# A change to a kernel

A Trainium2 kernel in Tile. Each change is traced through the code before it is run; then its result is given, and at the end why.

## The inputs

From the reference program:

~~~python
D_MODEL = 2048
BATCH = 1
SEQ = 256
DEPTH = 1
GRID_W = 64
HEAD_DIM = 128
N_HEADS = D_MODEL // HEAD_DIM
N_HEADS_NA = N_HEADS // 4
N_HEADS_DIL = N_HEADS - N_HEADS_NA
W_NA = N_HEADS_NA * HEAD_DIM
W_DIL = N_HEADS_DIL * HEAD_DIM
NA_ROWS = 8
NA_COLS = 16
NA_QCOLS = 16
NA_KCOLS = NA_QCOLS + NA_COLS
DIL_PAIRS = ((128, 1), (512, 4), (2048, 16))
D_FF = 5632
PLE_DIM = 256
ROPE_THETA = 10000.0
EPS = 1e-6
NEG = -1e30
kernel_name = "hymba_style_na_dilated_macaron_encoder"
_drawn_inputs = setup_inputs
def setup_inputs(seed: int = 0) -> dict:
    key = jax.random.key(seed)
    ks = jax.random.split(key, 24)
    D = D_MODEL
    f32 = jnp.float32
    def nrm(k, shape, scale):
        return jax.random.normal(k, shape, f32) * scale
    def gain(k):
        return 1.0 + 0.05 * jax.random.normal(k, (DEPTH, D), f32)
    return {
        "x": nrm(ks[0], (BATCH, SEQ, D), 1.0),
        "p": nrm(ks[1], (DEPTH, BATCH, SEQ, PLE_DIM), 1.0),
        "ffn1_pre_g": gain(ks[2]),
        "ffn1_w_gate": nrm(ks[3], (DEPTH, D, D_FF), D ** -0.5),
        "ffn1_w_up": nrm(ks[4], (DEPTH, D, D_FF), D ** -0.5),
        "ffn1_w_down": nrm(ks[5], (DEPTH, D_FF, D), D_FF ** -0.5),
        "ffn1_post_g": gain(ks[6]),
        "mix_pre_g": gain(ks[7]),
        "w_qkv": nrm(ks[8], (DEPTH, D, 3 * D), D ** -0.5),
        "na_rpb": nrm(ks[9], (DEPTH, N_HEADS_NA, 2 * NA_ROWS - 1, 2 * NA_COLS - 1), 0.1),
        "out_g": gain(ks[10]),
        "w_o": nrm(ks[11], (DEPTH, D, D), D ** -0.5),
        "mix_post_g": gain(ks[12]),
        "ffn2_pre_g": gain(ks[13]),
        "ffn2_w_gate": nrm(ks[14], (DEPTH, D, D_FF), D ** -0.5),
        "ffn2_w_up": nrm(ks[15], (DEPTH, D, D_FF), D ** -0.5),
        "ffn2_w_down": nrm(ks[16], (DEPTH, D_FF, D), D_FF ** -0.5),
        "ffn2_post_g": gain(ks[17]),
        "ple_pre_g": gain(ks[18]),
        "w_ple_gate": nrm(ks[19], (DEPTH, D, D), D ** -0.5),
        "w_ple_proj": nrm(ks[20], (DEPTH, PLE_DIM, D), PLE_DIM ** -0.5),
        "ple_post_g": gain(ks[21]),
    }
def setup_inputs(seed=0):
    import zlib
    import numpy as np
    out = dict(_drawn_inputs(seed))
    spreads = {}
    factors = {'ffn2_pre_g': 2.84, 'ffn2_post_g': 4.12, 'ple_pre_g': 18.896, 'ple_post_g': 3.03}
    for name, (base, spread) in spreads.items():
        noise = np.random.default_rng([zlib.crc32(name.encode()), seed]).standard_normal(out[name].shape)
        drawn = base * np.exp(spread * noise) if base else spread * noise
        out[name] = __import__('jax').numpy.asarray(drawn.astype(out[name].dtype))
    for name, factor in factors.items():
        out[name] = (out[name] * factor).astype(out[name].dtype)
    return out
~~~

## The kernel

This version passes the check below.

~~~python
from contextlib import ExitStack
import concourse.bass as bass
import concourse.tile as tile
from concourse import mybir
from concourse.masks import make_identity
from concourse._compat import with_exitstack
F32 = mybir.dt.float32
F32R = mybir.dt.float32r
AF = mybir.ActivationFunctionType
ALU = mybir.AluOpType
AX = mybir.AxisListType
PSUM = bass.MemoryType.PSUM
P = 128
D = 2048
S = 256
NT = S // P
DFF = 5632
PLE = 256
HD = 128
GW = 64
NB = 512
KB = NB // P
EPS = 1e-6
SUPER = 8
MID = 3
BIG = 3.0e38
@with_exitstack
def encoder_layer(ctx: ExitStack, tc: tile.TileContext, a: dict, out: bass.AP):
    nc = tc.nc
    const = ctx.enter_context(tc.tile_pool(name="const", bufs=1))
    resid = ctx.enter_context(tc.tile_pool(name="resid", bufs=1))
    acts = ctx.enter_context(tc.tile_pool(name="acts", bufs=1))
    wpool = ctx.enter_context(tc.tile_pool(name="wpool", bufs=3))
    work = ctx.enter_context(tc.tile_pool(name="work", bufs=2))
    small = ctx.enter_context(tc.tile_pool(name="small", bufs=4))
    ps_acc = ctx.enter_context(tc.tile_pool(name="ps_acc", bufs=4, space=PSUM))
    ps_tr = ctx.enter_context(tc.tile_pool(name="ps_tr", bufs=2, space=PSUM))
    ps_o = ctx.enter_context(tc.tile_pool(name="ps_o", bufs=2, space=PSUM))
    ident = const.tile([P, P], F32, name="ident")
    make_identity(nc, ident)
    mhalf = const.tile([P, 16], F32, name="mhalf")
    nc.gpsimd.memset(mhalf, -0.5)
    nc.scalar.activation(mhalf[:, 15:], mhalf[:, :1], AF.Copy, scale=mhalf[:, :1])
    def load_rows(w, r0, n, c0, pool=wpool, bufs=3):
        raw = pool.tile([P, 4, NB], F32, name="raw", bufs=bufs)
        rows_ = w[r0 : r0 + n * P, c0 : c0 + NB]
        raw_loads.append(nc.sync.dma_start(raw[:, :n], rows_.rearrange("(k p) n -> p k n", p=P)))
        return raw
    def split(raw):
        n = raw.shape[1]
        wh = wpool.tile([P, 2, NB], F32R, name="wh", bufs=6)
        wl = wpool.tile([P, 2, NB], F32R, name="wl", bufs=6)
        splits[:] = [
            nc.scalar.copy(wh[:, :n], raw),
            nc.vector.tensor_tensor(wl[:, :n], raw, wh[:, :n].bitcast(F32), op=ALU.subtract),
        ]
        return [(wh[:, i], wl[:, i]) for i in range(n)]
    def load_parts(w, r0, nk, c0):
        parts = []
        for k0 in range(0, nk, 4):
            n = min(4, nk - k0)
            raw = load_rows(w, r0 + k0 * P, n, c0)
            for j in range(0, n, 2):
                parts += split(raw[:, j : min(j + 2, n)])
        return parts
    def mac(acc, xs, parts, first=False, last=False, low_last=False):
        if low_last:
            for i, ((xh, xl), (wh, wl)) in enumerate(zip(xs, parts)):
                nc.tensor.matmul(acc, xh, wh, start=first and i == 0, stop=False)
                nc.tensor.matmul(acc, xh, wl, start=False, stop=False)
            for i, ((xh, xl), (wh, wl)) in enumerate(zip(xs, parts)):
                nc.tensor.matmul(acc, xl, wh, start=False, stop=last and i == len(parts) - 1)
            return
        for i, ((xh, xl), (wh, wl)) in enumerate(zip(xs, parts)):
            lead, tail = first and i == 0, last and i == len(parts) - 1
            nc.tensor.matmul(acc, xh, wh, start=lead, stop=False, skip_group_check=True)
            nc.tensor.matmul(acc, xl, wh, start=False, stop=False, skip_group_check=True)
            nc.tensor.matmul(acc, xh, wl, start=False, stop=tail, skip_group_check=True)
    def of_tile(lhs, t):
        tok = slice(t * P, (t + 1) * P)
        return [(hi[:, tok], lo[:, tok]) for hi, lo in lhs]
    later, raw_loads, splits, ffn_pool, sums_pool = [], [], [], [None], [None]
    def product(
        acc, lhs, w, r0, c0, first=True, last=True, steps=None, ahead=None, mid=None, jobs=True, low_last=False
    ):
        nk = len(lhs)
        s0 = 0
        for n in steps or [nk % SUPER] * (nk % SUPER > 0) + [SUPER] * (nk // SUPER):
            if ahead is not None:
                ahead(s0)
            parts = load_parts(w, r0 + s0 * P, n, c0)
            for t in range(NT):
                xs = of_tile(lhs[s0 : s0 + n], t)
                lead, tail = first and s0 == 0, last and s0 + n == nk
                cut = n - MID if mid is not None and t == NT - 1 and s0 + n == nk else 0
                if cut > 0:
                    mac(acc[t], xs[:cut], parts[:cut], first=lead)
                    lead = False
                if mid is not None and t == NT - 1 and s0 + n == nk:
                    mid()
                cut = max(cut, 0)
                mac(acc[t], xs[cut:], parts[cut:], first=lead, last=tail, low_last=low_last)
            s0 += n
            if jobs:
                run_later()
    def halves(lhs, a_, b_):
        n = len(lhs) // 2
        for r0 in (0, n):
            for acc, w, c0 in (a_, b_):
                product(
                    acc, lhs[r0 : r0 + n], w, r0 * P, c0, first=r0 == 0, last=r0 > 0, steps=[KB, KB],
                    low_last=True,
                )
    def run_later():
        for job in later:
            job()
        later.clear()
    def pair_product(lhs, sums, wa, ca, wb, cb, fill):
        k1, k2 = slice(0, KB), slice(KB, 2 * KB)
        a11, a12, a22 = of_tile(lhs[k1], 0), of_tile(lhs[k2], 0), of_tile(lhs[k2], 1)
        s1, s2, s3, s4 = sums
        def bank(name):
            return ps_acc.tile([P, NB], F32, name=f"pair_{name}", tag="acc")
        def kept(name, x):
            t = ffn_pool[0].tile([P, NB], F32, name=name, tag="part", bufs=4)
            nc.scalar.copy(t, x)
            return t
        def blocks(w, k, c):
            raw = ffn_pool[0].tile([P, KB, NB], F32, name="raw_b", bufs=4)
            rows_ = w[k * P : (k + KB) * P, c : c + NB]
            raw_loads.append(nc.sync.dma_start(raw, rows_.rearrange("(k p) n -> p k n", p=P)))
            return raw
        def split4(raw):
            return split(raw[:, :2]) + split(raw[:, 2:])
        def add(out_, x, y, op=ALU.add):
            nc.vector.tensor_tensor(out_, x, y, op=op)
        def rest(w, k, c, accs_, last=False):
            parts = load_parts(w, k * P, KB, c)
            for t, acc, lead in accs_:
                mac(acc, of_tile(lhs[k : k + KB], t), parts, first=lead, last=last)
        ra1, rb1 = blocks(wa, 0, ca), blocks(wb, 0, cb)
        rb2 = blocks(wb, KB, cb)
        g1, u0 = bank("g1"), bank("u0")
        mac(g1, a11, split4(ra1), first=True, last=True)
        g0_ = kept("g0_s", g1)
        add(ra1, ra1, rb1)
        mac(u0, s1, split4(ra1), first=True, last=True)
        u1_ = kept("u1_s", u0)
        run_later()
        add(ra1, ra1, rb2)
        mac(g1, s2, split4(ra1), last=True)
        u0_ = kept("u0_s", g1)
        fill()
        u1 = bank("u1")
        rest(wb, 2 * KB, cb, [(1, u1, True), (0, u0, False)])
        mac(u0, s4, split4(rb2))
        add(rb2, rb1, rb2)
        ra2 = blocks(wa, KB, ca)
        fill()
        rest(wb, 3 * KB, cb, [(1, u1, False), (0, u0, False)], last=True)
        add(u0_, u0, u0_, ALU.subtract)
        mac(g1, s3, split4(rb2), last=True)
        add(u1_, u1_, g1, ALU.subtract)
        add(u1_, u1, u1_)
        fill()
        g0 = bank("g0")
        mac(g0, a12, split4(ra2), first=True)
        add(ra1, ra1, ra2)
        mac(g1, a22, split4(ra1))
        fill()
        for k in (2 * KB, 3 * KB):
            rest(wa, k, ca, [(0, g0, False), (1, g1, False)], last=k == 3 * KB)
        assert len(lhs) == 4 * KB
        add(g0_, g0, g0_)
        return (g0_, g1), (u0_, u1_)
    def accs(name):
        return [ps_acc.tile([P, NB], F32, name=f"{name}{t}", tag="acc") for t in range(NT)]
    def gain(pool, g, c0, name, tag, bufs):
        t = pool.tile([P, NB], F32, name=name, tag=tag, bufs=bufs)
        nc.sync.dma_start(t, bass.AP(tensor=g.tensor, offset=g.offset + c0, ap=[[0, P], [1, NB]]))
        return t
    def rsqrt_mean(v, n, scale):
        m = small.tile([P, 1], F32, name="m")
        r = small.tile([P, 1], F32, name="r", bufs=30)
        c = scale * scale
        nc.vector.tensor_reduce(m, v, axis=AX.X, op=ALU.add)
        nc.vector.tensor_scalar(m, m, c / n, c * EPS, op0=ALU.mult, op1=ALU.add)
        nc.gpsimd.tensor_tensor(r, m, mhalf[:, :1], op=ALU.pow)
        return r
    def squares(x, acc_col):
        sq = work.tile([P, NB], F32, name="sq", tag="sq")
        nc.scalar.activation(sq, x, AF.Square, accum_out=acc_col)
    def transposed_split(x, hi, lo, t, g=None, pool=work, tag="sq", bufs=2):
        tr = ps_tr.tile([P, KB, P], F32, name="tr", tag="tr")
        for k in range(KB):
            nc.tensor.transpose(tr[:, k], x[:, k * P : (k + 1) * P], ident)
        tok = slice(t * P, (t + 1) * P)
        if g is not None:
            y = pool.tile([P, KB, P], F32, name="y_g", tag=tag, bufs=bufs)
            nc.vector.tensor_tensor(y, tr, g.unsqueeze(2).broadcast_to([P, KB, P]), op=ALU.mult)
            tr = y
        nc.scalar.copy(hi[:, :, tok], tr)
        nc.vector.tensor_tensor(lo[:, :, tok], tr, hi[:, :, tok].bitcast(F32), op=ALU.subtract)
        return tr
    def token_sums(*parts):
        n_all = sum(p_[0].shape[1] for p_ in parts)
        hi, lo = (
            sums_pool[0].tile([P, 2, 2, n_all, P], F32R, name=f"sums_{x}", tag=f"sums_{x}", bufs=1) for x in "hl"
        )
        k0 = 0
        for a11, a12, a21, a22 in parts:
            n = a11.shape[1]
            y = [work.tile([P, 2, 2, P], F32, name="y_s", tag="sq")[:, :, :n] for _ in range(2)]
            nc.vector.tensor_tensor(y[0][:, 0], a21, a22, op=ALU.subtract)
            nc.vector.tensor_tensor(y[0][:, 1], y[0][:, 0], a11, op=ALU.subtract)
            nc.vector.tensor_tensor(y[1][:, 0], a11, a21, op=ALU.subtract)
            nc.vector.tensor_tensor(y[1][:, 1], a12, y[0][:, 1], op=ALU.add)
            for i in range(2):
                hi_, lo_ = (x[:, i, :, k0 : k0 + n] for x in (hi, lo))
                nc.scalar.copy(hi_, y[i])
                nc.vector.tensor_tensor(lo_, y[i], hi_.bitcast(F32), op=ALU.subtract)
            k0 += n
        return [
            [(hi[:, i, j, k], lo[:, i, j, k]) for k in range(n_all)]
            for i in range(2)
            for j in range(2)
        ]
    def new_split(pool, name, bufs):
        hi = pool.tile([P, KB, S], F32R, name=f"{name}_h", tag=f"{name}_h", bufs=bufs)
        lo = pool.tile([P, KB, S], F32R, name=f"{name}_l", tag=f"{name}_l", bufs=bufs)
        return hi, lo
    def rows(blocks):
        return [(hi[:, k], lo[:, k]) for hi, lo in blocks for k in range(KB)]
    h = resid.tile([P, NT, D], F32, name="h")
    row_g = const.tile([P, 5, D // P], F32, name="row_g")
    nc.sync.dma_start(row_g, a["row_gT"].rearrange("p (i k) -> p i k", i=5))
    xT = a["xT"].rearrange("(k p) s -> p k s", p=P)
    x_blocks = [new_split(acts, "u", D // NB) for _ in range(D // NB)]
    x_first = []
    def load_x(k):
        if k % 2:
            return
        hi, lo = (u[:, k % KB : k % KB + 2] for u in x_blocks[k // KB])
        if k < 2 * KB:
            xb = ffn_pool[0].tile([P, 2, S], F32, name="xb", tag="part", bufs=4)
        else:
            xb = ffn_pool[0].tile([P, 2, S], F32, name="xb", tag="gs", bufs=2)
        nc.sync.dma_start(xb, xT[:, k : k + 2])
        for i in range(2):
            g = row_g[:, 0, k + i : k + i + 1]
            nc.scalar.activation(hi[:, i], xb[:, i], AF.Copy, scale=g)
            nc.vector.scalar_tensor_tensor(
                lo[:, i], xb[:, i], g, hi[:, i].bitcast(F32), op0=ALU.mult, op1=ALU.subtract
            )
        if k < 2 * KB:
            x_first.append(xb)
    def load_h(k):
        t = k // KB - 1
        if not 0 <= t < NT:
            return
        with tc.issue_after(raw_loads[-1].ins):
            nc.sync.dma_start(h[:, t], a["x"][t * P : (t + 1) * P])
    def prenorm_factor(t):
        ss = small.tile([P, D // NB], F32, name="ssh")
        for b in range(D // NB):
            squares(h[:, t, b * NB : (b + 1) * NB], ss[:, b : b + 1])
        return rsqrt_mean(ss, D, 1.0)
    last_f = {}
    def residual(fg, ssf, scale, blocks, rs, g, sums=None, y_pool=None):
        blocks += [new_split(acts, "u", D // NB) for _ in range(D // NB)]
        r, y0 = [], []
        for b0 in range(0, D // NB, 2):
            for t in range(NT):
                if b0 == 0:
                    r.append(rsqrt_mean(ssf[t], D, scale))
                for b in range(b0, b0 + 2):
                    cols = slice(b * NB, (b + 1) * NB)
                    fg_t = last_f.pop(t) if b == D // NB - 1 and t in last_f else fg[:, t, cols]
                    nc.vector.scalar_tensor_tensor(
                        h[:, t, cols], fg_t, r[t], h[:, t, cols], op0=ALU.mult, op1=ALU.add
                    )
                    y = transposed_split(
                        h[:, t, cols], *blocks[b], t, g[:, b * KB : (b + 1) * KB],
                        **(dict(pool=y_pool, tag="y0", bufs=4) if b < 2 and y_pool is not None else {}),
                    )
                    if b < 2:
                        y0.append(y)
                yield
        if sums is not None:
            later.append(
                lambda: sums.extend(token_sums(*([y[:, i : i + 2] for y in y0] for i in (0, 2))))
            )
        later.append(lambda: rs.extend(prenorm_factor(t) for t in range(NT)))
    def square_sums():
        return [small.tile([P, D // NB], F32, name="ssf") for _ in range(NT)]
    def swiglu(pool, f, ssf, res, blocks, rs, sums, w_gate, w_up, w_down, g_post):
        lhs = rows(blocks)
        ffn_pool[0] = pool
        f0 = 0
        def gated(x, t):
            y = pool.tile([P, NB], F32, name="gs", bufs=2)
            nc.scalar.activation(y, x, AF.Silu, scale=rs[t])
            return y
        def down_out(nb, b, t, acc, gp=None):
            f_t = f[:, t, b * NB : (b + 1) * NB]
            if nb == 0:
                nc.scalar.copy(f_t, acc)
            else:
                nc.vector.tensor_tensor(f_t, f_t, acc, op=ALU.add)
            if gp is not None:
                squares(f_t, ssf[t][:, b : b + 1])
                fg = f_t
                if b == D // NB - 1:
                    fg = last_f[t] = pool.tile([P, NB], F32, name="fg", tag="gs", bufs=2)
                nc.vector.tensor_tensor(fg, f_t, gp, op=ALU.mult)
        def down(nb, b, hid):
            acc = [ps_o.tile([P, NB], F32, name=f"down{t}", tag="o") for t in range(NT)]
            parts = load_parts(w_down, nb * NB, KB, b * NB)
            for t in range(NT):
                mac(acc[t], of_tile(rows([hid]), t), parts, first=True, last=True)
                down_out(nb, b, t, acc[t])
        nbs, waiting = DFF // NB, []
        def fill():
            if waiting and (job := waiting.pop(0)) is not None:
                job()
        for nb in range(nbs):
            c0 = nb * NB
            if True:
                if nb > 0:
                    gate, up = pair_product(lhs, sums, w_gate, c0, w_up, c0, fill)
                    gs = [gated(gate[t], t) for t in range(NT)]
                else:
                    gate, up = accs("gate"), accs("up")
                    if rs is None:
                        steps = [1, 1, 2, 4, 4, 4]
                        def ahead_gate(k):
                            for j in range(k, k + (4 if k >= KB else 1)):
                                load_x(j)
                        def ahead_up(k):
                            load_h(k)
                            if k == KB:
                                with tc.issue_after(splits[0].ins), tc.issue_after(splits[1].ins):
                                    for i, x in enumerate(x_first):
                                        g = row_g[:, 0, 2 * i : 2 * i + 2].unsqueeze(2).broadcast_to([P, 2, S])
                                        nc.vector.tensor_tensor(x, x, g, op=ALU.mult)
                                    half = [slice(t * P, (t + 1) * P) for t in range(NT)]
                                    sums[:] = token_sums(
                                        *([x[:, :, h_] for h_ in half for x in x_first[i::2]] for i in (0, 1))
                                    )
                        product(gate, lhs, w_gate, 0, c0, steps=steps, ahead=ahead_gate)
                        product(up, lhs, w_up, 0, c0, steps=[4] * 4, ahead=ahead_up)
                        rs = [prenorm_factor(t) for t in range(NT)]
                        gs = [gated(gate[t], t) for t in range(NT)]
                    else:
                        halves(lhs, (gate, w_gate, c0), (up, w_up, c0))
                        gs = [gated(gate[t], t) for t in range(NT)]
                hid = new_split(pool, "hid", 2)
                for t in range(NT):
                    y = up[t] if nb > 0 else pool.tile([P, NB], F32, name="hm", tag="part", bufs=4)
                    nc.vector.scalar_tensor_tensor(y, up[t], rs[t], gs[t], op0=ALU.mult, op1=ALU.mult)
                    later.append(lambda y=y, s_=hid, t=t: transposed_split(y, *s_, t))
            if nb < nbs - 1:
                waiting = [lambda b=b, nb=nb, h_=hid: down(nb, b, h_) for b in range(D // NB)]
                if nb == nbs - 2:
                    waiting[1:1], waiting[3:3] = [None], [None]
        for job in waiting:
            job()
        run_later()
        for b in range(D // NB):
            gp = gain(pool, g_post, b * NB, "g_post", "part", 4)
            acc = accs("down")
            def mid():
                down_out(nb, b, 0, acc[0], gp)
                if b == D // NB - 1:
                    next(res)
            product(acc, rows([hid]), w_down, nb * NB, b * NB, mid=mid)
            down_out(nb, b, 1, acc[1], gp)
    with tc.tile_pool(name="ffn1", bufs=2) as pool:
        f = pool.tile([P, NT, D], F32, name="f", bufs=1)
        sums_pool[0] = pool
        ssf, u_blocks, u_rs = square_sums(), [], []
        res = residual(f, ssf, 2.0, u_blocks, u_rs, row_g[:, 1])
        swiglu(
            pool, f, ssf, res, x_blocks, None, [],
            a["ffn1_w_gate"], a["ffn1_w_up"], a["ffn1_w_down"], a["ffn1_post_g"],
        )
        list(res)
    rs = u_rs
    mix = ctx.enter_context(ExitStack())
    pool = mix.enter_context(tc.tile_pool(name="mix", bufs=1))
    with ExitStack() as att:
        mconst = att.enter_context(tc.tile_pool(name="mconst", bufs=1))
        attn = att.enter_context(tc.tile_pool(name="attn", bufs=1))
        dil_bias = mconst.tile([P, NT, S], F32, name="dil_bias")
        nc.sync.dma_start(dil_bias, a["dil_bias"].rearrange("(t p) k -> p t k", p=P))
        na_mask = attn.tile([P, NT, S], F32, name="na_mask", tag="y", bufs=2)
        nc.sync.dma_start(na_mask, a["na_mask"].rearrange("(t p) k -> p t k", p=P))
        na_bias = [
            pool.tile([P, KB, S], F32, name="na_bias", tag=f"hid_{x}", bufs=4) for x in "hl"
        ]
        for t in range(NT):
            nc.sync.dma_start(na_bias[t], a["na_bias"][t * P : (t + 1) * P].rearrange("p (h k) -> p h k", h=KB))
            mask = na_mask[:, t].unsqueeze(1).broadcast_to([P, KB, S])
            nc.vector.tensor_tensor(na_bias[t], na_bias[t], mask, op=ALU.add)
        rope = mconst.tile([P, NT, 2, HD], F32, name="rope")
        nc.sync.dma_start(rope, a["rope"].rearrange("(t p) c d -> p t c d", p=P))
        lhs = rows(u_blocks)
        rq = []
        def query_factor():
            for t in range(NT):
                r = small.tile([P, 1], F32, name="rq", bufs=2)
                nc.vector.tensor_scalar(r, rs[t], HD**-0.5, 0.0, op0=ALU.mult, op1=ALU.add)
                rq.append(r)
        later.append(query_factor)
        def heads_transposed(acc, fac, rotate, name):
            hi, lo = (attn.tile([P, KB, S], F32R, name=f"{name}_{x}") for x in "hl")
            def turn(y, t):
                tr = ps_tr.tile([P, KB, P], F32, name="tr", tag="tr")
                for k in range(KB):
                    nc.tensor.transpose(tr[:, k], y[:, k].rearrange("p a d -> p (a d)"), ident)
                tok = slice(t * P, (t + 1) * P)
                nc.scalar.copy(hi[:, :, tok], tr)
                nc.vector.tensor_tensor(lo[:, :, tok], tr, hi[:, :, tok].bitcast(F32), op=ALU.subtract)
            for t in range(NT):
                y = attn.tile([P, KB, 2, HD // 2], F32, name="y", tag="y", bufs=2)
                src = acc[t].rearrange("p (h a d) -> p h a d", a=2, d=HD // 2)
                if rotate:
                    z = work.tile([P, KB, 2, HD // 2], F32, name="z", tag="sq")
                    cos = rope[:, t, 0].unsqueeze(1).broadcast_to([P, KB, HD])
                    nsin = rope[:, t, 1, : HD // 2].unsqueeze(1).broadcast_to([P, KB, HD // 2])
                    sin = rope[:, t, 1, HD // 2 :].unsqueeze(1).broadcast_to([P, KB, HD // 2])
                    nc.vector.scalar_tensor_tensor(
                        y.rearrange("p h a d -> p h (a d)"), acc[t].rearrange("p (h d) -> p h d", d=HD),
                        fac[t], cos, op0=ALU.mult, op1=ALU.mult,
                    )
                    nc.vector.scalar_tensor_tensor(
                        z[:, :, 0], src[:, :, 1], fac[t], nsin, op0=ALU.mult, op1=ALU.mult
                    )
                    nc.vector.scalar_tensor_tensor(
                        z[:, :, 1], src[:, :, 0], fac[t], sin, op0=ALU.mult, op1=ALU.mult
                    )
                    nc.vector.tensor_tensor(y, y, z, op=ALU.add)
                else:
                    nc.scalar.activation(y, src, AF.Copy, scale=fac[t])
                later.append(lambda y=y, t=t: turn(y, t))
            return hi, lo
        def attend(qT, kT, v, bias, o_split, g):
            for t in range(NT):
                tok = slice(t * P, (t + 1) * P)
                o = ps_o.tile([P, KB, HD], F32, name="o", tag="o")
                den = small.tile([P, KB], F32, name="den")
                for h0 in range(0, KB, 2):
                    sc = ps_tr.tile([P, 2, S], F32, name="sc", tag="tr")
                    pr = attn.tile([P, 2, S], F32, name="pr", bufs=2)
                    for j in range(2):
                        hh = h0 + j
                        for i, (x, y) in enumerate(((0, 0), (1, 0), (0, 1))):
                            nc.tensor.matmul(
                                sc[:, j], qT[x][:, hh, tok], kT[y][:, hh], start=i == 0, stop=i == 2
                            )
                    for j in range(2):
                        hh = h0 + j
                        sb = attn.tile([P, S], F32, name="sb", bufs=2)
                        nmax = small.tile([P, 1], F32, name="nmax")
                        nc.vector.tensor_tensor_reduce(
                            sb, sc[:, j], bias(t, hh), -1.0, BIG,
                            op0=ALU.add, op1=ALU.min, accum_out=nmax,
                        )
                        nc.scalar.activation(
                            pr[:, j], sb, AF.Exp, bias=nmax, scale=-1.0, accum_out=den[:, hh : hh + 1]
                        )
                    pt = ps_tr.tile([P, 2, NT, P], F32, name="pt", tag="tr")
                    for j in range(2):
                        for kt in range(NT):
                            nc.tensor.transpose(pt[:, j, kt], pr[:, j, kt * P : (kt + 1) * P], ident)
                    pts = attn.tile([P, 2, NT, P], F32, name="pts", bufs=2)
                    nc.scalar.copy(pts, pt)
                    for j in range(2):
                        hh = h0 + j
                        for kt in range(NT):
                            nc.tensor.matmul(
                                o[:, hh], pts[:, j, kt], v[:, kt, hh * HD : (hh + 1) * HD],
                                start=kt == 0, stop=kt == NT - 1,
                            )
                sq = work.tile([P, KB, HD], F32, name="sq", tag="sq")
                nc.scalar.activation(sq, o, AF.Square)
                ss = small.tile([P, KB], F32, name="sso")
                nc.vector.tensor_reduce(ss, sq, axis=AX.X, op=ALU.add)
                d2 = small.tile([P, KB], F32, name="d2")
                nc.vector.scalar_tensor_tensor(d2, den, HD * EPS, den, op0=ALU.mult, op1=ALU.mult)
                nc.vector.tensor_tensor(ss, ss, d2, op=ALU.add)
                nc.vector.tensor_scalar(ss, ss, 1.0 / HD, 0.0, op0=ALU.mult, op1=ALU.add)
                ro = small.tile([P, KB], F32, name="ro")
                nc.gpsimd.tensor_tensor(ro, ss, mhalf[:, :KB], op=ALU.pow)
                on = attn.tile([P, KB, HD], F32, name="on", bufs=2)
                nc.vector.tensor_tensor(
                    on, o, ro.unsqueeze(2).broadcast_to([P, KB, HD]), op=ALU.mult
                )
                on = on.rearrange("p h d -> p (h d)")
                later.append(lambda on=on, t=t: transposed_split(on, *o_split, t, g, pool=pool, tag="y0"))
        w_na, w_dil = 4 * HD, 12 * HD
        o_blocks = []
        for g in range(4):
            if g == 0:
                c = (0, w_na, 2 * w_na)
            else:
                c = tuple(3 * w_na + i * w_dil + (g - 1) * NB for i in range(3))
            if g == 0:
                acc, acc_k = accs("q"), accs("k")
                halves(lhs, (acc, a["w_qkv"], c[0]), (acc_k, a["w_qkv"], c[1]))
                qT = heads_transposed(acc, rq, g > 0, "qT")
                kT = heads_transposed(acc_k, rs, g > 0, "kT")
            else:
                acc = accs("q")
                product(acc, lhs, a["w_qkv"], 0, c[0])
                qT = heads_transposed(acc, rq, g > 0, "qT")
                acc = accs("k")
                product(acc, lhs, a["w_qkv"], 0, c[1])
                kT = heads_transposed(acc, rs, g > 0, "kT")
            acc = accs("v")
            product(acc, lhs, a["w_qkv"], 0, c[2])
            v = attn.tile([P, NT, NB], F32, name="v")
            for t in range(NT):
                nc.scalar.activation(v[:, t], acc[t], AF.Copy, scale=rs[t])
            o_split = new_split(pool, "hid", 4)
            if g == 0:
                bias = lambda t, hh: na_bias[t][:, hh]
            else:
                bias = lambda t, hh: dil_bias[:, t]
            attend(qT, kT, v, bias, o_split, row_g[:, 4, g * KB : (g + 1) * KB])
            o_blocks.append(o_split)
    lhs = rows(o_blocks)
    ffn2 = ctx.enter_context(ExitStack())
    f_pool = sums_pool[0] = ffn2.enter_context(tc.tile_pool(name="f2", bufs=1, side="right"))
    pool2 = mix.enter_context(tc.tile_pool(name="mix_f", bufs=1))
    f = f_pool.tile([P, NT, D], F32, name="f")
    ssf, u_blocks, u_sums, rs = square_sums(), [], [], []
    res = residual(f, ssf, 1.0, u_blocks, rs, row_g[:, 2], u_sums, pool2)
    early = 12
    def mix_out(b, acc, t, gp):
        squares(acc[t], ssf[t][:, b : b + 1])
        nc.vector.tensor_tensor(f[:, t, b * NB : (b + 1) * NB], acc[t], gp, op=ALU.mult)
    started = []
    for b in range(2):
        acc = accs("mo")
        product(acc, lhs[:early], a["w_o"], 0, b * NB, last=False, jobs=b > 0)
        started.append(acc)
    for b in range(D // NB):
        gp = gain(pool2, a["mix_post_g"], b * NB, "g_post", "gain", 2)
        acc = started[b] if b < 2 else accs("mo")
        def mid():
            mix_out(b, acc, 0, gp)
            if b == D // NB - 1:
                next(res)
        k0 = early if b < 2 else 0
        product(acc, lhs[k0:], a["w_o"], k0 * P, b * NB, first=k0 == 0, mid=mid)
        mix_out(b, acc, 1, gp)
    list(res)
    mix.close()
    p_h = f_pool.tile([P, PLE // P, S], F32R, name="p_h")
    p_l = f_pool.tile([P, PLE // P, S], F32R, name="p_l")
    with tc.tile_pool(name="ffn2", bufs=2) as pool:
        pT = pool.tile([P, PLE // P, S], F32, name="pT", tag="part", bufs=4)
        nc.sync.dma_start(pT, a["pT"].rearrange("(k p) s -> p k s", p=P))
        nc.scalar.copy(p_h, pT)
        nc.vector.tensor_tensor(p_l, pT, p_h.bitcast(F32), op=ALU.subtract)
        f = f_pool.tile([P, NT, D], F32, name="f")
        ssf, ple_blocks, ple_rs = square_sums(), [], []
        res = residual(f, ssf, 2.0, ple_blocks, ple_rs, row_g[:, 3])
        swiglu(
            pool, f, ssf, res, u_blocks, rs, u_sums,
            a["ffn2_w_gate"], a["ffn2_w_up"], a["ffn2_w_down"], a["ffn2_post_g"],
        )
    pool = ctx.enter_context(tc.tile_pool(name="ple", bufs=1))
    p_rows = [(p_h[:, k], p_l[:, k]) for k in range(PLE // P)]
    pp = []
    for b in range(D // NB):
        acc = accs("pp")
        product(acc, p_rows, a["w_ple_proj"], 0, b * NB)
        for t in range(NT):
            y = pool.tile([P, NB], F32, name="pp", bufs=NT * D // NB)
            nc.scalar.copy(y, acc[t])
            pp.append(y)
    list(res)
    ffn2.close()
    rs = ple_rs
    lhs = rows(ple_blocks)
    z = pool.tile([P, NT, D], F32, name="z")
    ssz = square_sums()
    for b in range(D // NB):
        cols = slice(b * NB, (b + 1) * NB)
        gp = gain(pool, a["ple_post_g"], b * NB, "g_post", "gain", 2)
        if b < 2:
            if b == 0:
                pg = [accs("pg"), accs("pg")]
                halves(lhs, *((pg[i], a["w_ple_gate"], i * NB) for i in range(2)))
            acc = pg[b]
        else:
            acc = accs("pg")
            product(acc, lhs, a["w_ple_gate"], 0, b * NB)
        for t in range(NT):
            s = pool.tile([P, NB], F32, name="sig", bufs=2)
            nc.scalar.activation(s, acc[t], AF.Sigmoid, scale=rs[t])
            nc.vector.tensor_tensor(s, s, pp[b * NT + t], op=ALU.mult)
            squares(s, ssz[t][:, b : b + 1])
            nc.vector.tensor_tensor(z[:, t, cols], s, gp, op=ALU.mult)
    for t in range(NT):
        r = rsqrt_mean(ssz[t], D, 1.0)
        for b in range(D // NB):
            cols = slice(b * NB, (b + 1) * NB)
            nc.vector.scalar_tensor_tensor(
                z[:, t, cols], z[:, t, cols], r, h[:, t, cols], op0=ALU.mult, op1=ALU.add
            )
            nc.sync.dma_start(out[t * P : (t + 1) * P, cols], z[:, t, cols])
def _shape_constants():
    import numpy as np
    inv = np.float32(10000.0) ** (-np.arange(0, HD, 2, dtype=np.float32) / np.float32(HD))
    ang = np.arange(S, dtype=np.float32)[:, None] * inv.astype(np.float32)[None, :]
    cos, sin = np.cos(ang).astype(np.float32), np.sin(ang).astype(np.float32)
    rope = np.stack([cos, cos, -sin, sin], axis=1).reshape(S, 2, HD)
    i, j = np.arange(S)[:, None], np.arange(S)[None, :]
    count = np.zeros((S, S), np.int64)
    for window, dil in ((128, 1), (512, 4), (2048, 16)):
        reach = window // (2 * dil)
        count += ((i - j) % dil == 0) & (np.abs(i // dil - j // dil) <= reach)
    dil_bias = np.where(count > 0, np.log(np.maximum(count, 1)), -1e30).astype(np.float32)
    qc, kc = np.arange(S)[:, None] % GW, np.arange(S)[None, :] % GW
    q0 = np.clip(qc - 8, 0, GW - 16)
    na_mask = np.where((kc >= q0) & (kc < q0 + 16), 0.0, -1e30).astype(np.float32)
    return {"rope": rope, "dil_bias": dil_bias, "na_mask": na_mask}
def _bias_rows(rpb):
    import numpy as np
    i, j = np.arange(S)[:, None], np.arange(S)[None, :]
    dr = j // GW - i // GW + 7
    dc = np.clip(j % GW - i % GW + 15, 0, 30)
    return rpb[:, dr, dc].transpose(1, 0, 2).reshape(S, -1)
_WEIGHTS = [
    "ffn1_w_gate", "ffn1_w_up", "ffn1_w_down", "w_qkv", "w_o",
    "ffn2_w_gate", "ffn2_w_up", "ffn2_w_down", "w_ple_gate", "w_ple_proj",
]
_ROW_GAINS = ["ffn1_pre_g", "mix_pre_g", "ffn2_pre_g", "ple_pre_g", "out_g"]
_GAINS = ["ffn1_post_g", "mix_post_g", "ffn2_post_g", "ple_post_g"]
def kernel(**inputs):
    import numpy as np
    import concourse.bacc as bacc
    from concourse.bass_utils import run_bass_kernel_spmd
    x = np.asarray(inputs["x"])[0]
    arrays = {
        "x": x,
        "xT": x.T,
        "pT": np.asarray(inputs["p"])[0, 0].T,
        "row_gT": np.concatenate(
            [np.asarray(inputs[n])[0].reshape(D // P, P).T for n in _ROW_GAINS], axis=1
        ),
        "na_bias": _bias_rows(np.asarray(inputs["na_rpb"])[0]),
    }
    for name in _WEIGHTS + _GAINS:
        arrays[name] = np.asarray(inputs[name])[0]
    arrays.update(_shape_constants())
    arrays = {k: np.ascontiguousarray(v) for k, v in arrays.items()}
    nc = bacc.Bacc("TRN2", target_bir_lowering=False, num_devices=1, dynamic_dma_scratch_size=512)
    aps = {
        k: nc.dram_tensor(f"in_{k}", v.shape, mybir.dt.from_np(v.dtype), kind="ExternalInput").ap()
        for k, v in arrays.items()
    }
    out = nc.dram_tensor("out", (S, D), F32, kind="ExternalOutput").ap()
    with tile.TileContext(nc) as tc:
        encoder_layer(tc, aps, out)
    r = run_bass_kernel_spmd(nc, [{f"in_{k}": v for k, v in arrays.items()}], core_ids=[0])
    return r.results[0]["out"].reshape(1, S, D)
~~~

## The check

Each version is built for the chip and then run in the instruction-level simulator with its race detector on. The run must end, and the outputs must be finite and agree with the reference within bounds. A version can fail by a data race, a semaphore race, a deadlock, NaN or inf, wrong values, a read of memory that it has not written, or a refusal by the build. The simulator fills memory that was never written with NaN and refuses most reads of bytes that still belong to an earlier tile. Tile gives a tile its slot at its first write; tiles of one tag take their slots in the order in which the code first writes them, while other ready work may be reordered; a deadlock over slots is found when the kernel is built.

## Change 1, to the kernel above

~~~diff
--- before.py
+++ after.py
@@ -15,6 +15,7 @@
 S = 256
 NT = S // P
 DFF = 5632
+FF_GROUPS = (2, 2, 2, 2, 2, 1)
 PLE = 256
 HD = 128
 GW = 64
@@ -115,7 +116,7 @@
         for job in later:
             job()
         later.clear()
-    def pair_product(lhs, sums, wa, ca, wb, cb, fill):
+    def pair_product(lhs, sums, wa, ca, wb, cb):
         k1, k2 = slice(0, KB), slice(KB, 2 * KB)
         a11, a12, a22 = of_tile(lhs[k1], 0), of_tile(lhs[k2], 0), of_tile(lhs[k2], 1)
         s1, s2, s3, s4 = sums
@@ -150,24 +151,20 @@
         add(ra1, ra1, rb2)
         mac(g1, s2, split4(ra1), last=True)
         u0_ = kept("u0_s", g1)
-        fill()
         u1 = bank("u1")
         rest(wb, 2 * KB, cb, [(1, u1, True), (0, u0, False)])
         mac(u0, s4, split4(rb2))
         add(rb2, rb1, rb2)
         ra2 = blocks(wa, KB, ca)
-        fill()
         rest(wb, 3 * KB, cb, [(1, u1, False), (0, u0, False)], last=True)
         add(u0_, u0, u0_, ALU.subtract)
         mac(g1, s3, split4(rb2), last=True)
         add(u1_, u1_, g1, ALU.subtract)
         add(u1_, u1, u1_)
-        fill()
         g0 = bank("g0")
         mac(g0, a12, split4(ra2), first=True)
         add(ra1, ra1, ra2)
         mac(g1, a22, split4(ra1))
-        fill()
         for k in (2 * KB, 3 * KB):
             rest(wa, k, ca, [(0, g0, False), (1, g1, False)], last=k == 3 * KB)
         assert len(lhs) == 4 * KB
@@ -301,33 +298,12 @@
             y = pool.tile([P, NB], F32, name="gs", bufs=2)
             nc.scalar.activation(y, x, AF.Silu, scale=rs[t])
             return y
-        def down_out(nb, b, t, acc, gp=None):
-            f_t = f[:, t, b * NB : (b + 1) * NB]
-            if nb == 0:
-                nc.scalar.copy(f_t, acc)
-            else:
-                nc.vector.tensor_tensor(f_t, f_t, acc, op=ALU.add)
-            if gp is not None:
-                squares(f_t, ssf[t][:, b : b + 1])
-                fg = f_t
-                if b == D // NB - 1:
-                    fg = last_f[t] = pool.tile([P, NB], F32, name="fg", tag="gs", bufs=2)
-                nc.vector.tensor_tensor(fg, f_t, gp, op=ALU.mult)
-        def down(nb, b, hid):
-            acc = [ps_o.tile([P, NB], F32, name=f"down{t}", tag="o") for t in range(NT)]
-            parts = load_parts(w_down, nb * NB, KB, b * NB)
-            for t in range(NT):
-                mac(acc[t], of_tile(rows([hid]), t), parts, first=True, last=True)
-                down_out(nb, b, t, acc[t])
-        nbs, waiting = DFF // NB, []
-        def fill():
-            if waiting and (job := waiting.pop(0)) is not None:
-                job()
-        for nb in range(nbs):
-            c0 = nb * NB
-            if True:
+        for gi, ng in enumerate(FF_GROUPS):
+            hid = []
+            for nb in range(f0, f0 + ng):
+                c0 = nb * NB
                 if nb > 0:
-                    gate, up = pair_product(lhs, sums, w_gate, c0, w_up, c0, fill)
+                    gate, up = pair_product(lhs, sums, w_gate, c0, w_up, c0)
                     gs = [gated(gate[t], t) for t in range(NT)]
                 else:
                     gate, up = accs("gate"), accs("up")
@@ -354,27 +330,36 @@
                     else:
                         halves(lhs, (gate, w_gate, c0), (up, w_up, c0))
                         gs = [gated(gate[t], t) for t in range(NT)]
-                hid = new_split(pool, "hid", 2)
+                split_ = new_split(pool, "hid", 2)
                 for t in range(NT):
                     y = up[t] if nb > 0 else pool.tile([P, NB], F32, name="hm", tag="part", bufs=4)
                     nc.vector.scalar_tensor_tensor(y, up[t], rs[t], gs[t], op0=ALU.mult, op1=ALU.mult)
-                    later.append(lambda y=y, s_=hid, t=t: transposed_split(y, *s_, t))
-            if nb < nbs - 1:
-                waiting = [lambda b=b, nb=nb, h_=hid: down(nb, b, h_) for b in range(D // NB)]
-                if nb == nbs - 2:
-                    waiting[1:1], waiting[3:3] = [None], [None]
-        for job in waiting:
-            job()
-        run_later()
-        for b in range(D // NB):
-            gp = gain(pool, g_post, b * NB, "g_post", "part", 4)
-            acc = accs("down")
-            def mid():
-                down_out(nb, b, 0, acc[0], gp)
-                if b == D // NB - 1:
-                    next(res)
-            product(acc, rows([hid]), w_down, nb * NB, b * NB, mid=mid)
-            down_out(nb, b, 1, acc[1], gp)
+                    later.append(lambda y=y, s_=split_, t=t: transposed_split(y, *s_, t))
+                hid.append(split_)
+            last = gi == len(FF_GROUPS) - 1
+            hrows = rows(hid)
+            for b in range(D // NB):
+                gp = gain(pool, g_post, b * NB, "g_post", "part", 4) if last else None
+                acc = accs("down")
+                def down_out(t):
+                    f_t = f[:, t, b * NB : (b + 1) * NB]
+                    if gi == 0:
+                        nc.scalar.copy(f_t, acc[t])
+                    else:
+                        nc.vector.tensor_tensor(f_t, f_t, acc[t], op=ALU.add)
+                    if last:
+                        squares(f_t, ssf[t][:, b : b + 1])
+                        fg = f_t
+                        if b == D // NB - 1:
+                            fg = last_f[t] = pool.tile([P, NB], F32, name="fg", tag="gs", bufs=2)
+                        nc.vector.tensor_tensor(fg, f_t, gp, op=ALU.mult)
+                def mid():
+                    down_out(0)
+                    if last and b == D // NB - 1:
+                        next(res)
+                product(acc, hrows, w_down, f0 * NB, b * NB, steps=[KB] * ng if b == 0 else None, mid=mid)
+                down_out(1)
+            f0 += ng
     with tc.tile_pool(name="ffn1", bufs=2) as pool:
         f = pool.tile([P, NT, D], F32, name="f", bufs=1)
         sums_pool[0] = pool
~~~

### Trace

**Step 1. The hunks in order.**
- The constant `FF_GROUPS = (2, 2, 2, 2, 2, 1)` is added; it sums to 11, and `DFF // NB` is 5632 / 512 = 11.
- `pair_product` loses its `fill` parameter and four `fill()` calls. It touches tags `acc`, `part`, `raw_b`, `raw` and `wh`/`wl`.
- The old `down_out`, `down` (tag `o` in `ps_o`), `fill`, `waiting` and the flat loop over `nb` go. A loop over groups replaces them, with `f0` as the base index.
- `hid` becomes a list of `split_` pairs, tags `hid_h`/`hid_l`, `bufs=2`.
- The tail with `run_later()` and the final down loop is removed. Each group gets a down loop over four `b`, in `accs("down")` of tag `acc`. It passes `steps=[KB] * ng if b == 0 else None` and `mid=mid`.

**Step 2. Indices into `w_down`.** `f0` starts at 0 in `swiglu` and grows by `f0 += ng`, giving 0, 2, 4, 6, 8, 10. Group 0 reads rows 0 to 1023 with `nk` = 8. Group 4 reads rows 4096 to 5119. Group 5 starts at 5120 with `nk` = 4 and ends at 5632, which is the tensor's height. `product` receives `f0 * NB` before the increment, so the indices are right.

**Step 3. PSUM tag `acc`, four banks.** Could a pair and a down product starve each other? `pair_product` takes `g1`, `u0`, `u1`, `g0`. Their last readers are `add(u0_, u0, u0_, ALU.subtract)`, `add(u1_, u1, u1_)`, `add(g0_, g0, g0_)` and `gated(gate[1], 1)`, all written before `accs("down")`. For `nb` = 0 the readers are `gated` and the `scalar_tensor_tensor` on `up[t]`, also earlier. Each down pair is drained by `down_out(0)` in `mid` and by `down_out(1)` afterwards. The reader of `acc[0]` in `mid` overlaps matmuls into `acc[1]`, another bank, so the PSUM page's collision rule is not met. No cycle appears here.

**Step 4. Tag `part`, four slots.** In group 1, `nb` = 2 leaves `u0_s` and `u1_s` alive until their transposes. At `nb` = 3 the calls `kept("g0_s", g1)` and `kept("u1_s", u0)` take the other two slots. Then `run_later()` consumes the old pair before `kept("u0_s", g1)`. Four slots suffice. In group 0 the two `hm` tiles play the same part. In group 5 two live tiles and one `g_post` are present when the down loop begins, so that fits too. The `gs` slots are free when `fg` is allocated, because the gate tiles were read by the earlier `scalar_tensor_tensor`.

**Step 5. `sums` and `rs` at `nb` = 1.** Are they filled before `s1, s2, s3, s4 = sums`? In the first feed-forward, `ahead_up` assigns `sums[:]` at `k == KB`. In the second, `later` jobs run inside `halves`, whose products call `run_later()` since `jobs` defaults to True. Both come before the unpacking.

**Step 6. When is `hid` written?** The only writer is the job `later.append(lambda y=y, s_=split_, t=t: transposed_split(y, *s_, t))`. It runs only at `run_later()`. Calls remaining on this path are the one inside `pair_product` and `if jobs: run_later()` at the end of each `product` step, after that step's matmuls.

Group 0, first trip: `nb` = 0 queues two jobs, and `pair_product` for `nb` = 1 runs them, so `hid[0]` is written. Then `nb` = 1 queues two more. The down product for `b` = 0 has `steps` [4, 4]. Step one reads only `lhs[0:4]`, which is `hid[0]`. `run_later()` then writes `hid[1]`, and step two reads it. Correct.

Group 2, a middle trip: `nb` = 4 is transposed inside the pair for `nb` = 5, and `nb` = 5 after the first down step. Correct. With two slots per `hid` tag, the writes for `nb` = 4 wait on readers in group 1's down loop, which were written earlier.

**Step 7. The last group.** `ng` = 1 and `nb` = 10. Inside its `pair_product`, `run_later()` comes before this trip's jobs exist. After the pair, `split_` is created and two jobs are queued. The loop over `nb` ends, and `b` = 0 calls `product` with `steps` = [4]. Does anything run the jobs before the matmuls? `gain`, `accs` and `rows` do not call `run_later()`, and `ahead` is None.

In that only step, `load_parts` loads four row blocks. For `t` = 0, `mac(acc[0], xs[0:], ...)` reads `hi[:, 0:128]` and `lo[:, 0:128]` of all four `k`. For `t` = 1, `cut` is 4 − 3 = 1: one block is multiplied, `mid()` runs, and three blocks follow. Only then does `run_later()` issue the two transposes that first write this `hid`.

So all 24 matmuls of `b` = 0 use a `hid` with no writer before them. The removed tail had a bare `run_later()` ahead of its loop; nothing replaces it here. The dependency the other way would make the transposes wait for these reads, so reordering cannot put the values there.

**Step 8. What that read meets.** Tile gives a slot at the first write, and this tile's first write follows its first read in the code. The two `hid_h` slots last belonged to `nb` = 8 and `nb` = 9. Whichever bytes the operand refers to, they are either unwritten or another tile's. Correct values for columns 0 to 511 of `f` cannot result. `b` = 1 to 3 run after the write and are sound.

**Step 9. Remaining places.** `next(res)` fires once, under `last and b == D // NB - 1`, with `last_f[0]` set by `down_out(0)` just before; `list(res)` follows `down_out(1)`. The closures use `acc`, `b` and `gp` within their own trip, so late binding does no harm. For `nk` = 8 at `b` > 0, `load_parts` makes four `wh` and four `wl` tiles, inside six slots.

**Step 10. Weighing.** The only fault found is the read of the last group's `hid` ahead of its first write, met in the first feed-forward on every schedule. It is forecast to show as a read of never-written or stale tile memory. A refusal or stall at build time is possible, because that tile has no slot when it is read, but it is the less likely form.

Verdict before the run: it reads memory that it has not written, or goes out of bounds (chance of passing: 3 in 100).

### Result

The version read memory that it had not written, or went out of bounds.

~~~text
RuntimeError: Attempt to read data for sbuf tensor hid_h_5181 (id: 887) accessed memory that's potentially conflicting with
  - hid_h_4245 (line 226, id: 729)
~~~

## Trying a fix

Step 7 found this fault: `hid_h_5181` (id 887) is likely the one-member group's `split_`, still without a writer, and `hid_h_4245` (id 729, line 226) an earlier holder of its bytes. The queued transposes must be issued before that group's first down product.

~~~diff
--- before.py
+++ after.py
@@ -339,4 +339,6 @@
             last = gi == len(FF_GROUPS) - 1
             hrows = rows(hid)
+            if ng == 1:
+                run_later()
             for b in range(D // NB):
                 gp = gain(pool, g_post, b * NB, "g_post", "part", 4) if last else None
~~~

With `ng` = 1 both transposes now write `hid_h` and `hid_l` before any down matmul names them; larger groups keep their deferral, since step one reads only `hid[0]`. The early jobs free two `part` slots before `g_post` and take `tr` banks with no other holder. `later` is cleared, so nothing runs twice. The remaining risk is a second fault hidden behind the first, in the later groups or in the second feed-forward. Chance of passing: 94 in 100.

The patched version passed the check.

The run confirms that the flush for `ng` = 1 removes the failing read and that the check meets no second fault behind it; it was not run on a chip. The patch cures the fault and adds only the order that the first down matmuls need. The grouping and the deferral in groups of two stay. The forecast's risk "in the later groups" is false for one feed-forward: the group with `ng` = 1 is the last in `FF_GROUPS`.

## Why change 1 failed

The deciding rule is the order of the code together with the stated slot rule: a tile gets its slot at its first write, so a read written ahead of that write has no value to wait for. The passing kernel was protected by a bare `run_later()` before its final down loop. A chip would be harmed: nothing puts the values there before the matmuls (not run).

The trace in hindsight. Steps 6 and 7 hold and decide the case. The recount agrees: four blocks, three products each and two token tiles make 24 matmuls, and `cut` is 1. Step 10 left a build refusal or stall open; the result settles that the version was built and stopped at the read. Step 8 left open whether the bytes were unwritten or another tile's; the message points to another tile's. The pass of the patched version bears out that the missing flush was the only fault the check meets.

To carry over. When deferred writers run at the end of each step of a product, check that each step reads only what was written before that step, and run the loop by hand for the shortest group: with a single step, the reads come before the deferred writes unless a separate flush stands ahead of it.
